# A change to a kernel

A Trainium2 kernel in Tile for eight cores. Each change is traced through the code before it is run; then its result is given, and at the end why.

## The inputs

From the reference program:

~~~python
D_MODEL = 1024
BATCH = 1
SEQ = 1024
DEPTH = 1
D_MIX = D_MODEL
GLA_HEADS = 4
GLA_DV = D_MIX // 2 // GLA_HEADS
GLA_DK = GLA_DV // 2
GLA_RANK = 16
GLA_GATE_TAU = 16.0
GLA_CHUNK = 64
SWA_HEADS = 8
SWA_KV_HEADS = 2
SWA_HEAD_DIM = D_MIX // 2 // SWA_HEADS
SWA_WINDOW = 128
N_EXPERTS = 32
TOP_K = 4
D_FF = D_MODEL
SWIGLU_LIMIT = 7.0
SWIGLU_ALPHA = 1.702
MOE_BLOCK = 128
NORM_EPS = 1e-5
SPLIT_SIZES = (
    GLA_HEADS * GLA_DK,
    GLA_HEADS * GLA_DK,
    GLA_HEADS * GLA_DV,
    GLA_HEADS * GLA_DV,
    GLA_RANK,
    SWA_HEADS * SWA_HEAD_DIM,
    SWA_KV_HEADS * SWA_HEAD_DIM,
    SWA_KV_HEADS * SWA_HEAD_DIM,
)
D_IN = sum(SPLIT_SIZES)
D_CAT = GLA_HEADS * GLA_DV + SWA_HEADS * SWA_HEAD_DIM
kernel_name = "hymba_gla_swa_sink_moe"
_drawn_inputs = setup_float32
def setup_float32(seed: int = 0) -> dict:
    key = jax.random.key(0)
    ks = jax.random.split(key, 20)
    f32 = jnp.float32
    def nrm(k, shape, scale):
        return jax.random.normal(k, shape, f32) * scale
    Ly = DEPTH
    return {
        "x": nrm(ks[0], (BATCH, SEQ, D_MODEL), 1.0),
        "norm1_g": 1.0 + nrm(ks[1], (Ly, D_MODEL), 0.02),
        "w_in": nrm(ks[2], (Ly, D_MODEL, D_IN), D_MODEL ** -0.5),
        "w_alpha_up": nrm(ks[3], (Ly, GLA_RANK, GLA_HEADS * GLA_DK), GLA_RANK ** -0.5),
        "b_alpha": nrm(ks[4], (Ly, GLA_HEADS * GLA_DK), 0.1) + 2.0,
        "gla_norm_g": 1.0 + nrm(ks[5], (Ly, GLA_DV), 0.02),
        "swa_sinks": nrm(ks[6], (Ly, SWA_HEADS), 0.5),
        "swa_norm_g": 1.0 + nrm(ks[7], (Ly, SWA_HEAD_DIM), 0.02),
        "w_out": nrm(ks[8], (Ly, D_CAT, D_MODEL), D_CAT ** -0.5),
        "norm2_g": 1.0 + nrm(ks[9], (Ly, D_MODEL), 0.02),
        "w_router": nrm(ks[10], (Ly, D_MODEL, N_EXPERTS), D_MODEL ** -0.5),
        "b_router": nrm(ks[11], (Ly, N_EXPERTS), 0.01),
        "w_glu": nrm(ks[12], (Ly, N_EXPERTS, D_MODEL, D_FF), D_MODEL ** -0.5),
        "b_glu": nrm(ks[13], (Ly, N_EXPERTS, D_FF), 0.01),
        "w_lin": nrm(ks[14], (Ly, N_EXPERTS, D_MODEL, D_FF), D_MODEL ** -0.5),
        "b_lin": nrm(ks[15], (Ly, N_EXPERTS, D_FF), 0.01),
        "w_down": nrm(ks[16], (Ly, N_EXPERTS, D_FF, D_MODEL), D_FF ** -0.5),
        "b_down": nrm(ks[17], (Ly, N_EXPERTS, D_MODEL), 0.01),
        "final_g": 1.0 + nrm(ks[18], (D_MODEL,), 0.02),
    }
def setup_float32(seed=0):
    import zlib
    import numpy as np
    out = dict(_drawn_inputs(seed))
    spreads = {}
    factors = {'swa_sinks': 8.0, 'b_glu': 8.0, 'b_lin': 22.288, 'b_down': 8.0, 'final_g': 8.439}
    for name, (base, spread) in spreads.items():
        noise = np.random.default_rng([zlib.crc32(name.encode()), seed]).standard_normal(out[name].shape)
        drawn = base * np.exp(spread * noise) if base else spread * noise
        out[name] = __import__('jax').numpy.asarray(drawn.astype(out[name].dtype))
    for name, factor in factors.items():
        out[name] = (out[name] * factor).astype(out[name].dtype)
    return out
def setup_inputs():
    return {k: jnp.asarray(v).astype(jnp.bfloat16) for k, v in setup_float32(0).items()}
~~~

## The kernel

This version passes the check below. Parts that the changes do not touch are left out, as marked.

~~~python
import contextlib
import numpy as np
from concourse import mybir
import concourse.bass as bass
from concourse.libnrt import PhysicalAddress, get_dma_mask_from_physical, logical_to_physical_core_id
BF = mybir.dt.bfloat16
F32 = mybir.dt.float32
FH = mybir.dt.float16
I32 = mybir.dt.int32
AF = mybir.ActivationFunctionType
OP = mybir.AluOpType
AX = mybir.AxisListType
GROUPS = [list(range(8))]
CAP = 256
WA, WB = 112, 56
EPS = 1e-5
BIG = 1e30
def input_shard_spec():
    return {}
def _core_table():
    t = np.zeros((8, 128, 16), np.float32)
    for r in range(8):
        for j in range(8):
            t[r, :, j] = 1.0 if j < r else 0.0
        t[r, :, 8] = BIG if r == 0 else 0.0
        t[r, :, 9] = float(r)
    return t
def kernel(tc, ins, outs):
    nc = tc.nc
    out = outs[0]
    PE, ACT, DVE, POOL, SP = nc.tensor, nc.scalar, nc.vector, nc.gpsimd, nc.sync
    core_d = nc.inline_tensor(_core_table(), name="coretab")
    hn_all = nc.dram_tensor("hn_all", [128, 8, 1024], FH)
    mst = [nc.dram_tensor(f"mst{i}", [8 * w, 2], F32) for i, w in enumerate((WA, WB))]
    y3 = nc.dram_tensor("y3", [8 * WB, 512], BF)
    pid = nc.partition_id()
    x = ins["x"]
    with contextlib.ExitStack() as st_:
# ... lines 39 to 43 left out
        def P(shape, dt, name):
            return sb0.tile(shape, dt, name=name)
        def T(shape, dt, name):
            return sb.tile(shape, dt, name=name)
        def PS(shape, dt=F32, name="ps"):
            return pp.tile(shape, dt, name=name, tag="ps")
        def after(i, j):
            tc.add_manual_dep(i.ins, j.ins.name, mybir.DependencyInfo(mybir.DependencyClass.Sync, mybir.DependencyReason.DATA))
        def order(i, j):
            tc.add_manual_dep(i.ins, j.ins.name, mybir.DependencyInfo(mybir.DependencyClass.NoSync, mybir.DependencyReason.DATA))
        def W(name):
            return wp.tile([128, 8, 1024], BF, name=name, tag="we", bufs=7)
# ... lines 56 to 61 left out
        wA, wS, wVR, wo = W("wA"), W("wS"), W("wVR"), W("wo")
# ... lines 63 to 83 left out
        sinks = T([128, 8], BF, "sinks")
# ... lines 85 to 102 left out
        ORDER = [(k, e) for e in range(4) for k in "gld"]
        def load_w(*idx, gates={}):
            todo = []
            for i in idx:
                kind, e = ORDER[i]
                t = wt[kind, e] = W(f"we{i}")
                src = ins[{"g": "w_glu", "l": "w_lin", "d": "w_down"}[kind]][0, bass.ds(pid * 4 + e, 1)].rearrange("o (c p) f -> (o p) c f", p=128)
                todo += [(q // 8, i, q % 8, t, src) for q in range(16)]
            for n, (h, i, k, t, src) in enumerate(sorted(todo, key=lambda v: v[:3])):
                d = SP.dma_start(out=t[:, k, h * 512:(h + 1) * 512], in_=src[:, k, h * 512:(h + 1) * 512])
                if n in gates:
                    after(d, gates[n])
# ... lines 115 to 128 left out
        ident, tri, ones = (P([128, 128], BF, n) for n in ("ident", "tri", "ones"))
        cmask = T([128, 128], BF, "cmask")
        idh = P([128, 128], FH, "idh")
        DVE.tensor_scalar(out=idh[:], in0=ij[:, 0:128], scalar1=0.0, scalar2=None, op0=OP.is_equal)
        DVE.tensor_scalar(out=ident[:], in0=ij[:, 0:128], scalar1=0.0, scalar2=None, op0=OP.is_equal)
        ident, idh, tri, ones, cmask = ident[:], idh[:], tri[:], ones[:], cmask[:]
        nhalf = P([128, 8], F32, "nhalf")
        DVE.memset(nhalf[:], -0.5)
        junk = P([128, 1024], BF, "junk")
        junk2 = T([128, 1024], BF, "junk2")
        def rms_rstd(ss, n, name, w=1):
            ms = P([128, w], F32, name + "_ms")
            DVE.tensor_scalar(out=ms[:], in0=ss, scalar1=1.0 / n, scalar2=EPS, op0=OP.mult, op1=OP.add)
            r = P([128, w], F32, name + "_r")
            POOL.tensor_tensor(out=r[:], in0=ms[:], in1=nhalf[:, 0:w], op=OP.pow)
            return r
# ... lines 145 to 147 left out
        DVE.scalar_tensor_tensor(out=junk2[:, 0:512], in0=xo[:, 512:1024], scalar=1.0, in1=xo[:, 512:1024], op0=OP.mult, op1=OP.mult,
                                 accum_out=ssx[:, 1:2])
        DVE.tensor_tensor(out=ssx[:, 0:1], in0=ssx[:, 0:1], in1=ssx[:, 1:2], op=OP.add)
        rx = rms_rstd(ssx[:, 0:1], 1024, "n1a")
        u = sb.tile([128, 1024], FH, name="u", tag="u", bufs=1)
        DVE.tensor_scalar(out=u[:, 0:512], in0=xo[:, 0:512], scalar1=rx[:], scalar2=None, op0=OP.mult)
        ACT.activation(u[:, 512:1024], xo[:, 512:1024], AF.Copy, scale=rx[:])
        vec = P([128, 128], F32, "vec")
# ... lines 156 to 158 left out
        def u_transposes(u, w, mid=None):
            tp = [PS([128, 4, 128], FH) for _ in range(2)]
            for k in range(8):
                PE.transpose(tp[k // 4][:, k % 4, :], u[:, k * 128:(k + 1) * 128], idh)
            if mid is not None:
                mid()
            DVE.tensor_tensor(out=uT[:, 0:4, w * 128:(w + 1) * 128], in0=tp[0][:],
                              in1=n1[:, 0:4, None].to_broadcast([128, 4, 128]), op=OP.mult)
            for k in range(4, 8):
                ACT.activation(uT[:, k, w * 128:(w + 1) * 128], tp[1][:, k - 4, :], AF.Copy, scale=n1[:, k:k + 1])
        def vectors():
            vps = PS([128, 10], BF)
            PE.transpose(vps[:], vrow[:], ident[0:10, 0:10])
            DVE.tensor_copy(vec[:, 66:76], vps[:])
        u_transposes(u, 1, vectors)
        uo = lambda k: uT[:, k, 128:256]
# ... lines 175 to 181 left out
        for hp in range(2):
# ... lines 183 to 185 left out
        for hp in range(2):
            PE.matmul(gps[:, hp, :], wau[:, hp * 128:(hp + 1) * 128], zT[:], start=True, stop=True)
        nba = T([128, 2], F32, "nba")
        DVE.tensor_scalar(out=nba[:], in0=vec[:, 74:76], scalar1=-1.0, scalar2=None, op0=OP.mult)
        spl = T([128, 2, 128], F32, "spl")
        for hp in range(2):
            ACT.activation(spl[:, hp, :], gps[:, hp, :], AF.Softplus, bias=nba[:, hp:hp + 1], scale=-1.0)
        ACT.activation(warm2[:], spl[:, 1, 0:1], AF.Exp)
        rst = T([128, 2, 2, 64], F32, "rst")
        DVE.memset(rst[:], 1.0)
        DVE.memset(rst[:, :, :, 0:1], 0.0)
        qpad = T([128, 4, 128], BF, "qpad")
        qin = T([128, 4, 128], BF, "qin")
        sq = T([128, 8, 128], FH, "sq")
        bcs = T([128, 2, 2, 64], F32, "bcs")
        f4 = lambda t: t.rearrange("p a b c -> p (a b c)")
        DVE.tensor_tensor_scan(out=f4(bcs[:]), data0=f4(rst[:]), data1=spl[:].rearrange("p a b -> p (a b)"), initial=0.0,
                               op0=OP.mult, op1=OP.add)
        eb = T([128, 2, 2, 64], F32, "eb")
        enb = T([128, 2, 2, 64], F32, "enb")
        ACT.activation(enb[:], bcs[:], AF.Exp, scale=1.0 / 16)
        eb_i = ACT.activation(eb[:], bcs[:], AF.Exp, scale=-1.0 / 16)
        sx = T([128, 2, 132], BF, "sx")
        Dc = T([128, 2, 1], F32, "Dc")
        for hp in range(2):
            for k in range(8):
                PE.matmul(qps[:, hp, :], wA[:, k, hp * 128:hp * 128 + 128], uo(k), start=k == 0, stop=k == 7)
        vps2 = PS([128, 512])
        for k in range(8):
            PE.matmul(vps2[:], uo(k), wVR[:, k, 0:512], start=k == 0, stop=k == 7)
        keT = T([128, 2, 128], BF, "keT")
        DVE.tensor_tensor(out=keT[:], in0=kps[:], in1=enb[:].rearrange("p a b c -> p a (b c)"), op=OP.mult)
        va = T([128, 512], FH, "va")
        DVE.tensor_copy(va[:], vps2[:])
        DVE.tensor_tensor(out=Dc[:], in0=eb[:, :, 0, 63:64], in1=eb[:, :, 1, 63:64], op=OP.mult)
        ktl = T([128, 2, 128], FH, "ktl")
        for hp in range(2):
            DVE.tensor_scalar(out=ktl[:, hp, 0:64], in0=keT[:, hp, 0:64], scalar1=Dc[:, hp, :], scalar2=None, op0=OP.mult)
            DVE.tensor_scalar(out=ktl[:, hp, 64:128], in0=keT[:, hp, 64:128], scalar1=eb[:, hp, 1, 63:64], scalar2=None, op0=OP.mult)
        ktp = PS([128, 2, 128], FH)
        for hp in range(2):
            PE.transpose(ktp[:, hp, :], ktl[:, hp, :], idh)
        ktn = T([128, 2, 128], FH, "ktn")
        DVE.tensor_copy(ktn[:], ktp[:])
        sps = PS([128, 2, 256])
        for hp in range(2):
            PE.matmul(sps[:, hp, :], ktn[:, hp, :], va[:, hp * 256:(hp + 1) * 256], start=True, stop=True)
        DVE.tensor_copy(sx[:, :, 128:129], Dc[:])
        DVE.tensor_tensor(out=sx[:, :, 129:130], in0=Dc[:], in1=sx[:, :, 128:129], op=OP.subtract)
        DVE.memset(sx[:, :, 130:132], 0.0)
        DVE.tensor_copy(sx[0:64, :, 0:128], sps[0:64, :, 0:128])
        ACT.activation(sx[64:128, :, 0:128], sps[64:128, :, 128:256], AF.Copy)
        sall = T([128, 8, 264], BF, "sall")
        with tc.collective(replica_groups=GROUPS, shared_outs=[sall[:]], sems=1, stream="st") as cc:
            (recv,) = cc.sems
            sxf = sx[:].rearrange("p a b -> p (a b)")
            cc.remote_dma_broadcast_einops(sall[:], sxf, remote_sem=recv, repeat="R p f -> S p R f")
            cc.wait_inc(recv, 16, acquire=[sall[:]])
        DVE.memset(qpad[:], 0.0)
        DVE.memset(qin[:], 0.0)
        DVE.memset(sq[:], 0.0)
        for hp in range(2):
            for hf in range(2):
                p0 = hf * 64
                DVE.scalar_tensor_tensor(out=qpad[p0:p0 + 64, 2 * hp + hf, :], in0=qps[p0:p0 + 64, hp, :], scalar=0.125,
                                         in1=eb[p0:p0 + 64, hp].rearrange("p a b -> p (a b)"), op0=OP.mult, op1=OP.mult)
        for hp in range(2):
            q2 = slice(2 * hp, 2 * hp + 2)
            DVE.tensor_copy(qin[:, q2, 0:64], qpad[:, q2, 0:64])
            DVE.tensor_scalar(out=qin[:, q2, 64:128], in0=qpad[:, q2, 64:128], scalar1=eb[:, hp, 0, 63:64], scalar2=None, op0=OP.mult)
        ssp = T([128, 2], F32, "ssp")
        up = sb.tile([128, 1024], FH, name="up", tag="u", bufs=1)
        after(ACT.activation(junk[:], xp[:], AF.Square, accum_out=ssp[:, 0:1]), eb_i)
        rp_ = rms_rstd(ssp[:, 0:1], 1024, "n1b")
        DVE.tensor_scalar(out=up[:], in0=xp[:], scalar1=rp_[:], scalar2=None, op0=OP.mult)
        for j in range(4):
# ... lines 262 to 268 left out
        DVE.tensor_scalar(out=cmask, in0=ij[:, 0:128], scalar1=0.0, scalar2=None, op0=OP.is_ge)
# ... lines 270 to 273 left out
        At = T([128, 4, 128], FH, "At")
        DVE.tensor_tensor(out=At[:], in0=aps_[:], in1=cmask[:, None, :].to_broadcast([128, 4, 128]), op=OP.mult)
# ... lines 276 to 278 left out
        kT = T([128, 256], FH, "kT")
        ACT.activation(kT[:], kp[:], AF.Copy)
        rel = T([128, 256], F32, "rel")
        DVE.tensor_scalar(out=rel[:], in0=ij[:], scalar1=-1.0, scalar2=128.0, op0=OP.mult, op1=OP.add)
        m1 = T([128, 256], F32, "m1")
        DVE.tensor_scalar(out=m1[:], in0=rel[:], scalar1=0.0, scalar2=BIG, op0=OP.is_lt, op1=OP.mult)
        DVE.tensor_tensor(out=m1[:], in0=m1[:], in1=rel[:], op=OP.add)
        DVE.tensor_scalar(out=rel[:], in0=rel[:], scalar1=127.5, scalar2=BIG, op0=OP.is_gt, op1=OP.mult)
        relb = T([128, 256], BF, "relb")
        DVE.tensor_tensor(out=relb[:], in0=m1[:], in1=rel[:], op=OP.add)
        DVE.tensor_scalar(out=relb[:, 0:128], in0=relb[:, 0:128], scalar1=core[:, 8:9], scalar2=None, op0=OP.add)
        bias = T([128, 8, 256], BF, "bias")
        for h in range(8):
            DVE.tensor_scalar(out=bias[:, h, :], in0=relb[:], scalar1=-(2.0 ** -(h + 1)), scalar2=None, op0=OP.mult)
        vp = PS([128, 2, 128])
        for w in range(2):
            for k in range(8):
                PE.matmul(vp[:, w, :], uT[:, k, w * 128:(w + 1) * 128], wS[:, k, 640:768], start=k == 0, stop=k == 7)
        vb = T([128, 2, 128], FH, "vb")
        ACT.activation(vb[:], vp[:], AF.Copy)
        vps = PS([128, 74], BF)
        PE.transpose(vps[:], vrb[:], ident[0:74, 0:74])
        DVE.tensor_copy(vec[:, 0:66], vps[:, 0:66])
        n2c = P([128, 8], F32, "n2c")
        DVE.tensor_copy(n2c[:], vps[:, 66:74])
        mx = T([128, 8], F32, "mx")
        nm = T([128, 8], F32, "nm")
        den = T([128, 8], F32, "den")
        es = T([128, 8], F32, "es")
        pr = T([128, 8, 256], FH, "pr")
        def softmax(b):
            b2 = slice(2 * b, 2 * b + 2)
            sp_ = PS([128, 2, 256])
            for i in range(2):
                h = 2 * b + i
                PE.matmul(sp_[:, i, :], sq[:, h, :], kT[:], start=True, stop=False)
                PE.matmul(sp_[:, i, :], ident, bias[:, h, :], start=False, stop=True)
            ri = DVE.tensor_reduce(out=mx[:, b2], in_=sp_[:], axis=AX.X, op=OP.max)
            if b == 2:
                after(ri, sfx_i)
            DVE.tensor_tensor(out=mx[:, b2], in0=mx[:, b2], in1=sinks[:, b2], op=OP.max)
            DVE.tensor_scalar(out=nm[:, b2], in0=mx[:, b2], scalar1=-1.0, scalar2=None, op0=OP.mult)
            for i in range(2):
                h = 2 * b + i
                ACT.activation(pr[:, h, :], sp_[:, i, :], AF.Exp, bias=nm[:, h:h + 1], accum_out=den[:, h:h + 1])
        softmax(0)
        softmax(1)
        sal = sall[:].rearrange("p r (a b) -> p r a b", a=2)
        dm = T([128, 8, 2], F32, "dm")
        mk = core[:, 0:8][:, :, None].to_broadcast([128, 8, 2])
        DVE.tensor_tensor(out=dm[:], in0=sal[:, :, :, 128], in1=sal[:, :, :, 129], op=OP.add)
        DVE.scalar_tensor_tensor(out=dm[:], in0=dm[:], scalar=-1.0, in1=mk, op0=OP.add, op1=OP.mult)
        DVE.tensor_scalar(out=dm[:], in0=dm[:], scalar1=1.0, scalar2=None, op0=OP.add)
        sfx = T([128, 8, 2], F32, "sfx")
        DVE.memset(sfx[:], 1.0)
        for j in range(5, -1, -1):
            DVE.tensor_tensor(out=sfx[:, j, :], in0=sfx[:, j + 1, :], in1=dm[:, j + 1, :], op=OP.mult)
        sfx_i = DVE.tensor_tensor(out=sfx[:], in0=sfx[:], in1=mk, op=OP.mult)
        softmax(2)
        softmax(3)
        DVE.tensor_tensor(out=es[:], in0=sinks[:], in1=mx[:], op=OP.subtract)
        ACT.activation(es[:], es[:], AF.Exp)
        rp = PS([128, 512])
        for k in range(8):
            PE.matmul(rp[:], uo(k), wVR[:, k, 512:1024], start=k == 0, stop=k == 7)
        sg = T([128, 512], F32, "sg")
        ACT.activation(sg[:], rp[:], AF.Tanh, scale=0.5)
        dg = T([128, 7, 2, 128], FH, "dg")
        for hp in range(2):
            for j in range(7):
                di = (POOL if j in (2, 5) else DVE).tensor_scalar(out=dg[:, j, hp, :], in0=idh, scalar1=sfx[:, j, hp:hp + 1], scalar2=None, op0=OP.mult)
        sip = PS([128, 2, 128])
        for hp in range(2):
            for j in range(7):
                PE.matmul(sip[:, hp, :], dg[:, j, hp, :], sal[:, j, hp, 0:128], start=j == 0, stop=j == 6)
        Sb = T([128, 2, 128], BF, "Sb")
        DVE.tensor_copy(Sb[:], sip[:])
        si_ = DVE.tensor_scalar(out=sg[:], in0=sg[:], scalar1=0.5, scalar2=0.5, op0=OP.mult, op1=OP.add)
        after(si_, di)
        DVE.tensor_tensor(out=sg[:], in0=sg[:], in1=rp[:], op=OP.mult)
        oa = PS([128, 4, 128])
        for h in range(4):
            PE.matmul(oa[:, h, :], At[:, h, :], va[:, h * 128:(h + 1) * 128], start=True, stop=False)
            PE.matmul(oa[:, h, :], qin[:, h, :], Sb[:, h // 2, :], start=False, stop=True)
        cat = T([128, 1024], FH, "cat")
        cT = T([128, 8, 128], FH, "cT")
        ssa = T([128, 4], F32, "ssa")
        for h in range(4):
            ACT.activation((junk2 if h % 2 else junk)[:, h * 128:(h + 1) * 128], oa[:, h, :], AF.Square, accum_out=ssa[:, h:h + 1])
        ra = rms_rstd(ssa[:], 128, "na", 4)
        cpg = PS([128, 4, 128], FH)
        for h in range(4):
            DVE.scalar_tensor_tensor(out=cat[:, h * 128:(h + 1) * 128], in0=oa[:, h, :], scalar=ra[:, h:h + 1],
                                     in1=sg[:, h * 128:(h + 1) * 128], op0=OP.mult, op1=OP.mult)
            PE.transpose(cpg[:, h, :], cat[:, h * 128:(h + 1) * 128], idh)
        ACT.activation(cT[:, 0:4, :], cpg[:], AF.Copy, scale=vec[:, 64:65])
        hps = [PS([128, 512]) for _ in range(2)]
        def out_proj(k0, k1):
            for nh in range(2):
                for k in range(k0, k1):
                    PE.matmul(hps[nh][:], cT[:, k, :], wo[:, k, nh * 512:(nh + 1) * 512], start=k == 0, stop=k == 7)
        ede = T([128, 8], F32, "ede")
        pT = T([128, 16, 128], FH, "pT")
        ssb = T([128, 8], F32, "ssb")
        on2 = T([128, 8, 64], F32, "on2")
        rb = T([128, 8], F32, "rb")
        after(DVE.tensor_tensor(out=den[:], in0=den[:], in1=es[:], op=OP.add), di)
        DVE.scalar_tensor_tensor(out=ede[:], in0=den[:], scalar=64.0 * EPS, in1=den[:], op0=OP.mult, op1=OP.mult)
        opsl, h4s = [], [slice(0, 4), slice(4, 8)]
        for b in range(2):
            tp = [PS([128, 4, 128], FH) for _ in range(2)]
            for i in range(8):
                hh = b * 8 + i
                PE.transpose(tp[i // 4][:, i % 4, :], pr[:, hh // 2, (hh % 2) * 128:(hh % 2) * 128 + 128], idh)
            DVE.tensor_copy(pT[:, b * 8:b * 8 + 4, :], tp[0][:])
            if b:
                ACT.activation(pT[:, b * 8 + 4:b * 8 + 8, :], tp[1][:], AF.Copy)
            else:
                DVE.tensor_copy(pT[:, b * 8 + 4:b * 8 + 8, :], tp[1][:])
            ops = PS([128, 4, 64])
            for i in range(4):
                for w in range(2):
                    PE.matmul(ops[:, i, :], pT[:, 2 * (4 * b + i) + w, :], vb[:, w, b * 64:(b + 1) * 64], start=w == 0, stop=w == 1)
            opsl.append(ops)
            h4 = h4s[b]
            ACT.activation(on2[:, h4, :], ops[:], AF.Square)
            DVE.tensor_reduce(out=ssb[:, h4], in_=on2[:, h4, :], axis=AX.X, op=OP.add)
            DVE.tensor_tensor(out=ssb[:, h4], in0=ssb[:, h4], in1=ede[:, h4], op=OP.add)
            DVE.tensor_scalar(out=ssb[:, h4], in0=ssb[:, h4], scalar1=1.0 / 64, scalar2=None, op0=OP.mult)
            POOL.tensor_tensor(out=rb[:, h4], in0=ssb[:, h4], in1=nhalf[:, 0:4], op=OP.pow)
        out_proj(0, 4)
        for b in range(2):
            DVE.tensor_tensor(out=cat[:, 512 + b * 256:768 + b * 256].rearrange("p (h f) -> p h f", h=4), in0=opsl[b][:],
                              in1=rb[:, h4s[b], None].to_broadcast([128, 4, 64]), op=OP.mult)
            cps = PS([128, 2, 128], FH)
            for k in range(2):
                c0 = 512 + b * 256 + k * 128
                PE.transpose(cps[:, k, :], cat[:, c0:c0 + 128], idh)
            ACT.activation(cT[:, 4 + 2 * b:6 + 2 * b, :], cps[:], AF.Copy, scale=vec[:, 65:66])
            if b == 0:
                out_proj(4, 6)
        DVE.tensor_scalar(out=tri, in0=ij[:, 0:128], scalar1=0.0, scalar2=None, op0=OP.is_gt)
        DVE.memset(ones, 1.0)
        DVE.tensor_scalar(out=blc[:], in0=vec[:, 32:64], scalar1=1.0, scalar2=None, op0=OP.add)
        itk = P([128, 128], FH, "itk")
        POOL.iota(itk[:], [[8, 128]], base=0, channel_multiplier=0, allow_small_or_imprecise_dtypes=True)
        iota1 = P([128, 2, 128], BF, "iota1")
        POOL.iota(iota1[:], [[128, 2], [1, 128]], base=1, channel_multiplier=0, allow_small_or_imprecise_dtypes=True)
        rbase = P([128, 4, 8], F32, "rbase")
        POOL.iota(rbase[:, 0:3, :], [[0, 3], [WA, 8]], base=-2048, channel_multiplier=0, allow_small_or_imprecise_dtypes=True)
        POOL.iota(rbase[:, 3, :], [[WB, 8]], base=-2048 - WB, channel_multiplier=0, allow_small_or_imprecise_dtypes=True)
        tokf = P([128, 8], F32, "tokf")
        POOL.iota(tokf[:], [[1, 8]], base=0, channel_multiplier=8, allow_small_or_imprecise_dtypes=True)
        val = P([128, 4, 8, 3], FH, "val")
        DVE.tensor_copy(val[:, :, :, 1], tokf[:, None, :].to_broadcast([128, 4, 8]))
        rst8 = P([128, 4, 8], F32, "rst8")
        DVE.memset(rst8[:], 1.0)
# ... lines 436 to 440 left out
        DVE.tensor_tensor(out=trim[:], in0=tri, in1=ones, op=OP.subtract)
# ... lines 442 to 446 left out
        POOL.tensor_scalar(out=xr[:], in0=xo[:], scalar1=rx[:], scalar2=None, op0=OP.mult)
        erx = T([128, 1], F32, "erx")
        DVE.scalar_tensor_tensor(out=erx[:], in0=rx[:], scalar=EPS, in1=rx[:], op0=OP.mult, op1=OP.mult)
        wrn = T([128, 8, 32], FH, "wrn")
        DVE.tensor_tensor(out=wrn[:], in0=wrt, in1=n2c[:, :, None].to_broadcast([128, 8, 32]), op=OP.mult)
        htp = [PS([128, 4, 128], FH) for _ in range(2)]
        for nh in range(2):
# ... lines 454 to 463 left out
        after(DVE.tensor_tensor(out=hxg[:, 0:512], in0=h1x[:, 0:512], in1=n2b[:, 0:512], op=OP.mult), hT_i)
        ms2 = T([128, 2], F32, "ms2")
        r2 = T([128, 1], F32, "r2")
        DVE.tensor_scalar(out=ms2[:, 0:1], in0=ss2[:, 0:1], scalar1=1.0 / 1024, scalar2=erx[:], op0=OP.mult, op1=OP.add)
        mi = DVE.scalar_tensor_tensor(out=ms2[:, 1:2], in0=ss2[:, 1:2], scalar=1.0 / 1024, in1=ms2[:, 0:1], op0=OP.mult, op1=OP.add)
        POOL.tensor_tensor(out=r2[:], in0=ms2[:, 1:2], in1=nhalf[:, 0:1], op=OP.pow)
        after(DVE.tensor_tensor(out=hxg[:, 512:1024], in0=h1x[:, 512:1024], in1=n2b[:, 512:1024], op=OP.mult), mi)
# ... lines 471 to 477 left out
        def send_hn(half):
            rows = slice(32, 128) if half else slice(0, 32)
            hn_cc.remote_dma_broadcast_einops(hn_all[rows, :, :], hnb[rows, :], remote_sem=hn_cc.sems[half], repeat="R p f -> S p R f")
# ... lines 481 to 485 left out
        DVE.scalar_tensor_tensor(out=lg[:], in0=lp[:], scalar=r2[:], in1=brt[:], op0=OP.mult, op1=OP.add)
# ... lines 487 to 496 left out
        DVE.tensor_scalar(out=nmx[:], in0=m8[:, 0:1], scalar1=-1.0, scalar2=None, op0=OP.mult)
# ... lines 498 to 500 left out
        DVE.scalar_tensor_tensor(out=eg[:], in0=eg[:], scalar=1.0, in1=mko[:], op0=OP.mult, op1=OP.mult, accum_out=sge[:])
        DVE.reciprocal(sge[:], sge[:])
        G = P([128, 32], F32, "G")
        DVE.tensor_scalar(out=G[:], in0=eg[:], scalar1=sge[:], scalar2=None, op0=OP.mult)
        Gb = P([128, 32], FH, "Gb")
        Gb_i = DVE.tensor_copy(Gb[:], G[:])
        for nh in range(2):
# ... lines 508 to 510 left out
        for q, t in ((2, mall[:]), (0, hn_all[0:32, :, :]), (1, hn_all[32:128, :, :]), (3, gall[:])):
            hn_cc.wait_inc(hn_cc.sems[q], 16, acquire=[t])
        hn_cm.__exit__(None, None, None)
        at_cm.__exit__(None, None, None)
# ... lines 515 to 523 left out
        DVE.tensor_tensor_scan(out=fl(cum[:]), data0=fl(rst8[:]), data1=fl(msk[:]), initial=0.0, op0=OP.mult, op1=OP.add)
# ... lines 525 to 531 left out
        def windows():
            DVE.tensor_copy(shf[:, 1, :], msk[:, 0, :])
            DVE.tensor_tensor(out=shf[:, 2, :], in0=msk[:, 0, :], in1=msk[:, 1, :], op=OP.add)
            PE.matmul(psw[:, 0, :], tri, fl(msk[:]), start=True, stop=False)
            PE.matmul(psw[:, 0, :], ones, fl(shf[:]), start=False, stop=True)
            PE.matmul(psw[:, 1, 0:4], ones, cum[:, :, 7], start=True, stop=True)
            DVE.tensor_tensor(out=fl(wr[:]), in0=psw[:, 0, :], in1=fl(rbase[:]), op=OP.add)
            DVE.scalar_tensor_tensor(out=val[:, :, :, 0], in0=psw[:, 0, :].rearrange("p (a b) -> p a b", b=8), scalar=float(WA),
                                     in1=wr[:], op0=OP.is_lt, op1=OP.mult)
            DVE.tensor_scalar(out=cnf[:], in0=psw[:, 1, 0:4], scalar1=float(CAP), scalar2=1.0, op0=OP.min, op1=OP.max)
            DVE.tensor_copy(cni[:], cnf[:])
        BL = [(0, 128), (128, CAP - 128)]
# ... lines 544 to 552 left out
        def send_meta(e):
            for b, (s0, sn) in enumerate(BL):
                ph = e // 3
                i = POOL.indirect_dma_start(out=mst[ph][:, :], out_offset=bass.IndirectOffsetOnAxis(ap=sidx[e, b], axis=0),
                                            in_=meta[e][0:sn, b, :], in_offset=None, bounds_check=8 * (WB if ph else WA) - 1, oob_is_err=False)
                for q in mdone.setdefault(ph, []):
                    tc.declare_no_dep(i.ins, q.ins, reason="the window rows of two row blocks are disjoint")
                mdone[ph].append(i)
        meta = {}
        def expert_idx(e):
            Pm = sb.tile([128, 8, CAP], BF, name=f"Pm{e}", tag="Pm", bufs=2)
            ip = PS([128, 2, 3])
            for r in range(8):
                pop[e, r] = DVE.tensor_scalar(out=Pm[:, r, :].rearrange("p (a b) -> p a b", b=128), in0=iota1[:], scalar1=posm[:, e, r:r + 1],
                                  scalar2=None, op0=OP.is_equal)
            def count_mm(o, c0, c1):
                for b, (s0, sn) in enumerate(BL):
                    for r in range(8):
                        PE.matmul(o[0:sn, b, c0:c1], Pm[:, r, s0:s0 + sn], val[:, e, r, c0:c1], start=r == 0, stop=r == 7)
# ... lines 572 to 576 left out
            for b, (s0, sn) in enumerate(BL):
                gidx[e, b], sidx[e, b] = gi[0:sn, b:b + 1], si[0:sn, b:b + 1]
                t = sb.tile([128, 1024], FH, name=f"xg{e}{b}", tag="xg", bufs=6)
# ... lines 580 to 590 left out
        def expert_x(e):
            xt = sb.tile([128, 8, CAP], BF, name=f"xt{e}", tag="xt", bufs=2)
            for b, (s0, sn) in enumerate(BL):
                tp = [PS([128, 4, 128], FH) for _ in range(2)]
                for k in range(8):
                    PE.transpose(tp[k // 4][:, k % 4, :], xg[e, b][:, k * 128:(k + 1) * 128], idh)
                ACT.activation(xt[:, 0:4, s0:s0 + sn], tp[0][:], AF.Copy)
                DVE.tensor_copy(xt[:, 4:8, s0:s0 + sn], tp[1][:])
            xT[e] = xt
        reg = {}
        gi_i = {}
        def load_counts(nm_, eng):
            for j in range(4):
                v = eng.value_load(cni[0:1, j:j + 1])
                q = eng.shape_register(j)
                eng.move_shape([q], [[(1, v)]])
                reg[nm_, j] = q
# ... lines 608 to 643 left out
        def down_last(e):
# ... lines 645 to 647 left out
            def back(dc):
                if dc % 4 == 0:
                    ty[dc // 4] = [PS([128, 4, 128], BF) for _ in range(2)]
                for b, (s0, sn) in enumerate(BL):
                    PE.transpose(ty[dc // 4][b][:, dc % 4, :], yt[:, dc, s0:s0 + 128], ident)
            def emit(h):
                for b, (s0, sn) in enumerate(BL):
                    y = sb.tile([128, 4, 128], BF, name=f"yl{h}{b}", tag="y", bufs=4)
# ... lines 656 to 665 left out
            def mm(yp, dc, f0, f1):
                for f in range(f0, f1):
                    PE.matmul(dyn(yp[:, 0:CAP], "pe", e), wd[:, f, dc * 128:(dc + 1) * 128], dyn(hid[:, f, :], "pe", e),
                              start=f == 0, stop=f == 7)
# ... lines 670 to 690 left out
        def down(e):
            wd, hid, yt = wt["d", e], hids[e], yts[0]
            ty = []
            def back(dc):
                if dc == 0:
                    ty.extend(PS([128, 8, 128], BF) for _ in range(2))
                for b, (s0, sn) in enumerate(BL):
                    PE.transpose(ty[b][:, dc, :], yt[:, dc, s0:s0 + 128], ident)
            def mm(yp, dc, f0, f1):
                for f in range(f0, f1):
                    PE.matmul(dyn(yp[:, 0:CAP], "pe", e), wd[:, f, dc * 128:(dc + 1) * 128], dyn(hid[:, f, :], "pe", e),
                              start=f == 0, stop=f == 7)
# ... lines 703 to 721 left out
            for b in (0, 1):
                s0, sn = BL[b]
                y = sb.tile([128, 8, 128], BF, name=f"y{e}{b}", tag="y", bufs=4)
# ... lines 725 to 733 left out
        def exchange(dst, srcs, a, b, name, behind=()):
            with tc.collective(replica_groups=GROUPS, shared_outs=dst, sems=len(dst), stream=name) as cc:
                for d, src, sem in zip(dst, srcs, cc.sems):
                    cc.remote_dma_broadcast_einops(d, src, remote_sem=sem, rearrange="R (S a b) d -> S (R b) a d", sizes={"S": 8, "a": a, "b": b})
                    for j in behind:
                        order(cc.last_trigger, j)
                for d, sem in zip(dst, cc.sems):
                    cc.wait_inc(sem, 16, acquire=[d])
        hb = [T([128, 8, CAP], BF, f"hid{i}") for i in range(2)]
        for e in range(4):
# ... lines 744 to 746 left out
        for e in range(4):
# ... lines 748 to 770 left out
            if e == 0:
# ... lines 772 to 792 left out
                GT = T([32, 128], FH, "GT")
                DVE.tensor_copy(GT[:], gtp[:])
                mr = [T([128, 7, 2], F32, "mr0"), T([112, 4, 2], F32, "mr1")]
                with tc.collective(replica_groups=GROUPS, shared_outs=[mr[0][:], mr[1][:]], sems=2, stream="mt") as cc:
# ... lines 797 to 799 left out
                    for ph in range(2):
                        cc.wait_inc(cc.sems[ph], 16, acquire=[mr[ph][:]])
            if e == 2:
                sc = T([128, 11, 128], FH, "sc")
# ... lines 804 to 863 left out
        for nh in range(2):
# ... lines 865 to 868 left out
        for nh in range(2):
# ... lines 870 to 876 left out
        for nh in range(2):
# ... lines 878 to 880 left out
        DVE.tensor_tensor(out=hg[:, hs[0]], in0=h1[:, hs[0]], in1=fgb[:, hs[0]], op=OP.mult)
        DVE.tensor_scalar(out=ms3[:, 0:1], in0=ss3[:, 0:1], scalar1=1.0 / 1024, scalar2=EPS, op0=OP.mult, op1=OP.add)
        mi = DVE.scalar_tensor_tensor(out=ms3[:, 1:2], in0=ss3[:, 1:2], scalar=1.0 / 1024, in1=ms3[:, 0:1], op0=OP.mult, op1=OP.add)
        POOL.tensor_tensor(out=r3[:], in0=ms3[:, 1:2], in1=nhalf[:, 0:1], op=OP.pow)
        after(DVE.tensor_tensor(out=hg[:, hs[1]], in0=h1[:, hs[1]], in1=fgb[:, hs[1]], op=OP.mult), mi)
        ACT.activation(fo[:, hs[0]], hg[:, hs[0]], AF.Copy, scale=r3[:])
        DVE.tensor_scalar(out=fo[:, hs[1]], in0=hg[:, hs[1]], scalar1=r3[:], scalar2=None, op0=OP.mult)
        SP.dma_start(out=out[0, 0:128], in_=fo[:])
        with tc.collective(replica_groups=GROUPS, shared_outs=[fall[:]], sems=2, stream="fin") as cc:
            for arm in tc.SwitchCoreId([mybir.EngineType.Pool], n=128):
# ... lines 891 to 895 left out
                if r == 0:
                    cc.wait_entry_barrier(synchronizes=[])
                else:
                    cc.remote_dma(fall[:, r, :], fo[:], remote_sem=cc.sems[r // 4], pid=pa.pnc, routing_id=pa.rid, dma_engine_mask=lanes(r))
                if r == 0:
                    for g in range(2):
                        cc.wait_inc(cc.sems[g], sum(bin(lanes(q)).count("1") for q in range(4 * g, 4 * g + 4) if q), acquire=[fall[:, 4 * g:4 * g + 4, :]])
        for a, b in ((1, 4), (4, 8)):
            SP.dma_start(out=out[0, a * 128:b * 128].rearrange("(r p) f -> p r f", p=128), in_=fall[:, a:b, :])
~~~

## The check

Each version is built for the chip and then run in the instruction-level simulator with its race detector on. The run must end, and the outputs must be finite and agree with the reference within bounds. A version can fail by a data race, a semaphore race, a deadlock, NaN or inf, wrong values, a read of memory that it has not written, or a refusal by the build. The simulator fills memory that was never written with NaN and refuses most reads of bytes that still belong to an earlier tile. Tile gives a tile its slot at its first write; tiles of one tag take their slots in the order in which the code first writes them, while other ready work may be reordered; a deadlock over slots is found when the kernel is built. The race detector takes semaphore waits and drains, with what follows from them, as order. Queue order serves between TensorE's matmuls and transposes, except in the row-tile case below; on another engine it does not order a compute instruction's write after an earlier compute instruction's read, whatever the distance. It also counts as data races, when nothing orders them, two engines on one PSUM bank and 32-partition quadrant, reads included; two matmuls from different row tiles of one tiling mode into one bank and quadrant; and two Pool instructions in which different Q7 cores both read or both write the same 16 partitions, the cores being counted from each operand's start partition. A wait on an engine's compute instruction covers its earlier compute instructions. Most reads of SBUF or PSUM bytes last written under another tensor's name are refused, padding included.

## Change 1, to the kernel above

~~~diff
--- before.py
+++ after.py
@@ -205,8 +205,10 @@
         enb = T([128, 2, 2, 64], F32, "enb")
         ACT.activation(enb[:], bcs[:], AF.Exp, scale=1.0 / 16)
         eb_i = ACT.activation(eb[:], bcs[:], AF.Exp, scale=-1.0 / 16)
-        sx = T([128, 2, 132], BF, "sx")
-        Dc = T([128, 2, 1], F32, "Dc")
+        sx32 = T([128, 2, 66], F32, "sx")
+        sx = sx32[:].bitcast(BF)
+        Dc = sx32[:, :, 64:65]
+        DVE.memset(sx32[:, :, 65:66], 0.0)
         for hp in range(2):
             for k in range(8):
                 PE.matmul(qps[:, hp, :], wA[:, k, hp * 128:hp * 128 + 128], uo(k), start=k == 0, stop=k == 7)
@@ -217,10 +219,10 @@
         DVE.tensor_tensor(out=keT[:], in0=kps[:], in1=enb[:].rearrange("p a b c -> p a (b c)"), op=OP.mult)
         va = T([128, 512], FH, "va")
         DVE.tensor_copy(va[:], vps2[:])
-        DVE.tensor_tensor(out=Dc[:], in0=eb[:, :, 0, 63:64], in1=eb[:, :, 1, 63:64], op=OP.mult)
+        DVE.tensor_tensor(out=Dc, in0=eb[:, :, 0, 63:64], in1=eb[:, :, 1, 63:64], op=OP.mult)
         ktl = T([128, 2, 128], FH, "ktl")
         for hp in range(2):
-            DVE.tensor_scalar(out=ktl[:, hp, 0:64], in0=keT[:, hp, 0:64], scalar1=Dc[:, hp, :], scalar2=None, op0=OP.mult)
+            DVE.tensor_scalar(out=ktl[:, hp, 0:64], in0=keT[:, hp, 0:64], scalar1=sx32[:, hp, 64:65], scalar2=None, op0=OP.mult)
             DVE.tensor_scalar(out=ktl[:, hp, 64:128], in0=keT[:, hp, 64:128], scalar1=eb[:, hp, 1, 63:64], scalar2=None, op0=OP.mult)
         ktp = PS([128, 2, 128], FH)
         for hp in range(2):
@@ -230,17 +232,15 @@
         sps = PS([128, 2, 256])
         for hp in range(2):
             PE.matmul(sps[:, hp, :], ktn[:, hp, :], va[:, hp * 256:(hp + 1) * 256], start=True, stop=True)
-        DVE.tensor_copy(sx[:, :, 128:129], Dc[:])
-        DVE.tensor_tensor(out=sx[:, :, 129:130], in0=Dc[:], in1=sx[:, :, 128:129], op=OP.subtract)
-        DVE.memset(sx[:, :, 130:132], 0.0)
         DVE.tensor_copy(sx[0:64, :, 0:128], sps[0:64, :, 0:128])
         ACT.activation(sx[64:128, :, 0:128], sps[64:128, :, 128:256], AF.Copy)
-        sall = T([128, 8, 264], BF, "sall")
-        with tc.collective(replica_groups=GROUPS, shared_outs=[sall[:]], sems=1, stream="st") as cc:
+        sall32 = T([128, 8, 132], F32, "sall")
+        sall = sall32[:].bitcast(BF)
+        with tc.collective(replica_groups=GROUPS, shared_outs=[sall], sems=1, stream="st") as cc:
             (recv,) = cc.sems
-            sxf = sx[:].rearrange("p a b -> p (a b)")
-            cc.remote_dma_broadcast_einops(sall[:], sxf, remote_sem=recv, repeat="R p f -> S p R f")
-            cc.wait_inc(recv, 16, acquire=[sall[:]])
+            sxf = sx.rearrange("p a b -> p (a b)")
+            cc.remote_dma_broadcast_einops(sall, sxf, remote_sem=recv, repeat="R p f -> S p R f")
+            cc.wait_inc(recv, 16, acquire=[sall])
         DVE.memset(qpad[:], 0.0)
         DVE.memset(qin[:], 0.0)
         DVE.memset(sq[:], 0.0)
@@ -301,120 +301,158 @@
         DVE.tensor_copy(vec[:, 0:66], vps[:, 0:66])
         n2c = P([128, 8], F32, "n2c")
         DVE.tensor_copy(n2c[:], vps[:, 66:74])
+        class Keep:
+            def __init__(self, eng):
+                self.eng = eng
+            def __getattr__(self, name):
+                f = getattr(self.eng, name)
+                return lambda *a, **k: tc.keep_in_program_order(f(*a, **k))
+        kPE, kACT, kDVE, kPOOL = (Keep(e) for e in (PE, ACT, DVE, POOL))
         mx = T([128, 8], F32, "mx")
         nm = T([128, 8], F32, "nm")
         den = T([128, 8], F32, "den")
         es = T([128, 8], F32, "es")
         pr = T([128, 8, 256], FH, "pr")
-        def softmax(b):
-            b2 = slice(2 * b, 2 * b + 2)
+        sps_ = []
+        for b in range(4):
             sp_ = PS([128, 2, 256])
+            sps_.append(sp_)
             for i in range(2):
                 h = 2 * b + i
-                PE.matmul(sp_[:, i, :], sq[:, h, :], kT[:], start=True, stop=False)
-                PE.matmul(sp_[:, i, :], ident, bias[:, h, :], start=False, stop=True)
-            ri = DVE.tensor_reduce(out=mx[:, b2], in_=sp_[:], axis=AX.X, op=OP.max)
-            if b == 2:
-                after(ri, sfx_i)
-            DVE.tensor_tensor(out=mx[:, b2], in0=mx[:, b2], in1=sinks[:, b2], op=OP.max)
-            DVE.tensor_scalar(out=nm[:, b2], in0=mx[:, b2], scalar1=-1.0, scalar2=None, op0=OP.mult)
+                kPE.matmul(sp_[:, i, :], sq[:, h, :], kT[:], start=True, stop=False)
+                kPE.matmul(sp_[:, i, :], ident, bias[:, h, :], start=False, stop=True)
+        def row_max(b):
+            b2 = slice(2 * b, 2 * b + 2)
+            kDVE.tensor_reduce(out=mx[:, b2], in_=sps_[b][:], axis=AX.X, op=OP.max)
+        def neg_max(b):
+            b2 = slice(2 * b, 2 * b + 2)
+            kDVE.tensor_tensor(out=mx[:, b2], in0=mx[:, b2], in1=sinks[:, b2], op=OP.max)
+            kDVE.tensor_scalar(out=nm[:, b2], in0=mx[:, b2], scalar1=-1.0, scalar2=None, op0=OP.mult)
+        def exps(b):
             for i in range(2):
                 h = 2 * b + i
-                ACT.activation(pr[:, h, :], sp_[:, i, :], AF.Exp, bias=nm[:, h:h + 1], accum_out=den[:, h:h + 1])
-        softmax(0)
-        softmax(1)
-        sal = sall[:].rearrange("p r (a b) -> p r a b", a=2)
-        dm = T([128, 8, 2], F32, "dm")
+                kACT.activation(pr[:, h, :], sps_[b][:, i, :], AF.Exp, bias=nm[:, h:h + 1], accum_out=den[:, h:h + 1])
+        sal = sall.rearrange("p r (a b) -> p r a b", a=2)
+        sal32 = sall32[:].rearrange("p r (a b) -> p r a b", a=2)
         mk = core[:, 0:8][:, :, None].to_broadcast([128, 8, 2])
-        DVE.tensor_tensor(out=dm[:], in0=sal[:, :, :, 128], in1=sal[:, :, :, 129], op=OP.add)
-        DVE.scalar_tensor_tensor(out=dm[:], in0=dm[:], scalar=-1.0, in1=mk, op0=OP.add, op1=OP.mult)
-        DVE.tensor_scalar(out=dm[:], in0=dm[:], scalar1=1.0, scalar2=None, op0=OP.add)
-        sfx = T([128, 8, 2], F32, "sfx")
-        DVE.memset(sfx[:], 1.0)
-        for j in range(5, -1, -1):
-            DVE.tensor_tensor(out=sfx[:, j, :], in0=sfx[:, j + 1, :], in1=dm[:, j + 1, :], op=OP.mult)
-        sfx_i = DVE.tensor_tensor(out=sfx[:], in0=sfx[:], in1=mk, op=OP.mult)
-        softmax(2)
-        softmax(3)
-        DVE.tensor_tensor(out=es[:], in0=sinks[:], in1=mx[:], op=OP.subtract)
-        ACT.activation(es[:], es[:], AF.Exp)
+        dm = T([128, 16, 2], F32, "dm")
+        p2 = T([128, 13, 2], F32, "p2")
+        p4 = T([128, 11, 2], F32, "p4")
+        p4m = T([128, 8, 2], F32, "p4m")
+        sfx = T([128, 7, 2], FH, "sfx")
+        dg = T([128, 7, 2, 128], FH, "dg")
         rp = PS([128, 512])
         for k in range(8):
-            PE.matmul(rp[:], uo(k), wVR[:, k, 512:1024], start=k == 0, stop=k == 7)
+            kPE.matmul(rp[:], uo(k), wVR[:, k, 512:1024], start=k == 0, stop=k == 7)
         sg = T([128, 512], F32, "sg")
-        ACT.activation(sg[:], rp[:], AF.Tanh, scale=0.5)
-        dg = T([128, 7, 2, 128], FH, "dg")
+        DVE.memset(dm[:, 8:16, :], 1.0)
+        row_max(0)
+        neg_max(0)
+        exps(0)
+        kDVE.scalar_tensor_tensor(out=dm[:, 0:8, :], in0=sal32[:, :, :, 64], scalar=-1.0, in1=mk, op0=OP.add, op1=OP.mult)
+        row_max(1)
+        kDVE.tensor_scalar(out=dm[:, 0:8, :], in0=dm[:, 0:8, :], scalar1=1.0, scalar2=None, op0=OP.add)
+        kDVE.tensor_tensor(out=mx[:, 2:4], in0=mx[:, 2:4], in1=sinks[:, 2:4], op=OP.max)
+        kDVE.tensor_tensor(out=p2[:], in0=dm[:, 1:14, :], in1=dm[:, 2:15, :], op=OP.mult)
+        kDVE.tensor_scalar(out=nm[:, 2:4], in0=mx[:, 2:4], scalar1=-1.0, scalar2=None, op0=OP.mult)
+        exps(1)
+        kACT.activation(sg[:], rp[:], AF.Tanh, scale=0.5)
+        kDVE.tensor_tensor(out=p4[:], in0=p2[:, 0:11, :], in1=p2[:, 2:13, :], op=OP.mult)
+        kDVE.tensor_tensor(out=p4m[:], in0=p4[:, 0:8, :], in1=mk, op=OP.mult)
+        kDVE.tensor_tensor(out=sfx[:], in0=p4m[:, 0:7, :], in1=p4[:, 4:11, :], op=OP.mult)
+        for hp in range(2):
+            kDVE.tensor_tensor(out=dg[:, :, hp, :], in0=idh[:, None, :].to_broadcast([128, 7, 128]),
+                               in1=sfx[:, :, hp, None].to_broadcast([128, 7, 128]), op=OP.mult)
+        row_max(2)
+        neg_max(2)
+        exps(2)
+        row_max(3)
+        neg_max(3)
+        exps(3)
+        kDVE.tensor_tensor(out=es[:], in0=sinks[:], in1=mx[:], op=OP.subtract)
+        kACT.activation(es[:], es[:], AF.Exp)
+        sip = PS([128, 2, 128])
         for hp in range(2):
             for j in range(7):
-                di = (POOL if j in (2, 5) else DVE).tensor_scalar(out=dg[:, j, hp, :], in0=idh, scalar1=sfx[:, j, hp:hp + 1], scalar2=None, op0=OP.mult)
-        sip = PS([128, 2, 128])
-        for hp in range(2):
-            for j in range(7):
-                PE.matmul(sip[:, hp, :], dg[:, j, hp, :], sal[:, j, hp, 0:128], start=j == 0, stop=j == 6)
+                kPE.matmul(sip[:, hp, :], dg[:, j, hp, :], sal[:, j, hp, 0:128], start=j == 0, stop=j == 6)
         Sb = T([128, 2, 128], BF, "Sb")
-        DVE.tensor_copy(Sb[:], sip[:])
-        si_ = DVE.tensor_scalar(out=sg[:], in0=sg[:], scalar1=0.5, scalar2=0.5, op0=OP.mult, op1=OP.add)
-        after(si_, di)
-        DVE.tensor_tensor(out=sg[:], in0=sg[:], in1=rp[:], op=OP.mult)
+        kDVE.tensor_copy(Sb[:], sip[:])
         oa = PS([128, 4, 128])
         for h in range(4):
-            PE.matmul(oa[:, h, :], At[:, h, :], va[:, h * 128:(h + 1) * 128], start=True, stop=False)
-            PE.matmul(oa[:, h, :], qin[:, h, :], Sb[:, h // 2, :], start=False, stop=True)
+            kPE.matmul(oa[:, h, :], At[:, h, :], va[:, h * 128:(h + 1) * 128], start=True, stop=False)
+            kPE.matmul(oa[:, h, :], qin[:, h, :], Sb[:, h // 2, :], start=False, stop=True)
+        kDVE.tensor_scalar(out=sg[:], in0=sg[:], scalar1=0.5, scalar2=0.5, op0=OP.mult, op1=OP.add)
+        kDVE.tensor_tensor(out=sg[:], in0=sg[:], in1=rp[:], op=OP.mult)
         cat = T([128, 1024], FH, "cat")
         cT = T([128, 8, 128], FH, "cT")
         ssa = T([128, 4], F32, "ssa")
         for h in range(4):
-            ACT.activation((junk2 if h % 2 else junk)[:, h * 128:(h + 1) * 128], oa[:, h, :], AF.Square, accum_out=ssa[:, h:h + 1])
-        ra = rms_rstd(ssa[:], 128, "na", 4)
-        cpg = PS([128, 4, 128], FH)
-        for h in range(4):
-            DVE.scalar_tensor_tensor(out=cat[:, h * 128:(h + 1) * 128], in0=oa[:, h, :], scalar=ra[:, h:h + 1],
-                                     in1=sg[:, h * 128:(h + 1) * 128], op0=OP.mult, op1=OP.mult)
-            PE.transpose(cpg[:, h, :], cat[:, h * 128:(h + 1) * 128], idh)
-        ACT.activation(cT[:, 0:4, :], cpg[:], AF.Copy, scale=vec[:, 64:65])
-        hps = [PS([128, 512]) for _ in range(2)]
-        def out_proj(k0, k1):
-            for nh in range(2):
-                for k in range(k0, k1):
-                    PE.matmul(hps[nh][:], cT[:, k, :], wo[:, k, nh * 512:(nh + 1) * 512], start=k == 0, stop=k == 7)
+            kACT.activation((junk2 if h % 2 else junk)[:, h * 128:(h + 1) * 128], oa[:, h, :], AF.Square, accum_out=ssa[:, h:h + 1])
         ede = T([128, 8], F32, "ede")
         pT = T([128, 16, 128], FH, "pT")
         ssb = T([128, 8], F32, "ssb")
         on2 = T([128, 8, 64], F32, "on2")
         rb = T([128, 8], F32, "rb")
-        after(DVE.tensor_tensor(out=den[:], in0=den[:], in1=es[:], op=OP.add), di)
-        DVE.scalar_tensor_tensor(out=ede[:], in0=den[:], scalar=64.0 * EPS, in1=den[:], op0=OP.mult, op1=OP.mult)
         opsl, h4s = [], [slice(0, 4), slice(4, 8)]
-        for b in range(2):
+        def pr_transposes(b):
             tp = [PS([128, 4, 128], FH) for _ in range(2)]
             for i in range(8):
                 hh = b * 8 + i
-                PE.transpose(tp[i // 4][:, i % 4, :], pr[:, hh // 2, (hh % 2) * 128:(hh % 2) * 128 + 128], idh)
-            DVE.tensor_copy(pT[:, b * 8:b * 8 + 4, :], tp[0][:])
-            if b:
-                ACT.activation(pT[:, b * 8 + 4:b * 8 + 8, :], tp[1][:], AF.Copy)
-            else:
-                DVE.tensor_copy(pT[:, b * 8 + 4:b * 8 + 8, :], tp[1][:])
+                kPE.transpose(tp[i // 4][:, i % 4, :], pr[:, hh // 2, (hh % 2) * 128:(hh % 2) * 128 + 128], idh)
+            return tp
+        def values(b):
             ops = PS([128, 4, 64])
             for i in range(4):
                 for w in range(2):
-                    PE.matmul(ops[:, i, :], pT[:, 2 * (4 * b + i) + w, :], vb[:, w, b * 64:(b + 1) * 64], start=w == 0, stop=w == 1)
+                    kPE.matmul(ops[:, i, :], pT[:, 2 * (4 * b + i) + w, :], vb[:, w, b * 64:(b + 1) * 64], start=w == 0, stop=w == 1)
             opsl.append(ops)
-            h4 = h4s[b]
-            ACT.activation(on2[:, h4, :], ops[:], AF.Square)
-            DVE.tensor_reduce(out=ssb[:, h4], in_=on2[:, h4, :], axis=AX.X, op=OP.add)
-            DVE.tensor_tensor(out=ssb[:, h4], in0=ssb[:, h4], in1=ede[:, h4], op=OP.add)
-            DVE.tensor_scalar(out=ssb[:, h4], in0=ssb[:, h4], scalar1=1.0 / 64, scalar2=None, op0=OP.mult)
-            POOL.tensor_tensor(out=rb[:, h4], in0=ssb[:, h4], in1=nhalf[:, 0:4], op=OP.pow)
+        tp = pr_transposes(0)
+        kDVE.tensor_copy(pT[:, 0:4, :], tp[0][:])
+        kDVE.tensor_copy(pT[:, 4:8, :], tp[1][:])
+        values(0)
+        kACT.activation(on2[:, 0:4, :], opsl[0][:], AF.Square)
+        msa = T([128, 4], F32, "msa")
+        ra = T([128, 4], F32, "ra")
+        kDVE.tensor_scalar(out=msa[:], in0=ssa[:], scalar1=1.0 / 128, scalar2=EPS, op0=OP.mult, op1=OP.add)
+        kPOOL.tensor_tensor(out=ra[:], in0=msa[:], in1=nhalf[:, 0:4], op=OP.pow)
+        tp = pr_transposes(1)
+        kDVE.tensor_copy(pT[:, 8:12, :], tp[0][:])
+        kACT.activation(pT[:, 12:16, :], tp[1][:], AF.Copy)
+        values(1)
+        kDVE.tensor_tensor(out=den[:], in0=den[:], in1=es[:], op=OP.add)
+        kACT.activation(on2[:, 4:8, :], opsl[1][:], AF.Square)
+        kDVE.tensor_reduce(out=ssb[:, 0:4], in_=on2[:, 0:4, :], axis=AX.X, op=OP.add)
+        kDVE.scalar_tensor_tensor(out=ede[:], in0=den[:], scalar=64.0 * EPS, in1=den[:], op0=OP.mult, op1=OP.mult)
+        cpg = PS([128, 4, 128], FH)
+        def gla_cat(h):
+            kDVE.scalar_tensor_tensor(out=cat[:, h * 128:(h + 1) * 128], in0=oa[:, h, :], scalar=ra[:, h:h + 1],
+                                      in1=sg[:, h * 128:(h + 1) * 128], op0=OP.mult, op1=OP.mult)
+            kPE.transpose(cpg[:, h, :], cat[:, h * 128:(h + 1) * 128], idh)
+        def swa_ms(h4):
+            kDVE.tensor_tensor(out=ssb[:, h4], in0=ssb[:, h4], in1=ede[:, h4], op=OP.add)
+            kDVE.tensor_scalar(out=ssb[:, h4], in0=ssb[:, h4], scalar1=1.0 / 64, scalar2=None, op0=OP.mult)
+        gla_cat(0)
+        gla_cat(1)
+        kDVE.tensor_reduce(out=ssb[:, 4:8], in_=on2[:, 4:8, :], axis=AX.X, op=OP.add)
+        swa_ms(slice(0, 8))
+        kPOOL.tensor_tensor(out=rb[:], in0=ssb[:], in1=nhalf[:], op=OP.pow)
+        gla_cat(2)
+        gla_cat(3)
+        kACT.activation(cT[:, 0:4, :], cpg[:], AF.Copy, scale=vec[:, 64:65])
+        hps = [PS([128, 512]) for _ in range(2)]
+        def out_proj(k0, k1):
+            for nh in range(2):
+                for k in range(k0, k1):
+                    kPE.matmul(hps[nh][:], cT[:, k, :], wo[:, k, nh * 512:(nh + 1) * 512], start=k == 0, stop=k == 7)
         out_proj(0, 4)
         for b in range(2):
-            DVE.tensor_tensor(out=cat[:, 512 + b * 256:768 + b * 256].rearrange("p (h f) -> p h f", h=4), in0=opsl[b][:],
-                              in1=rb[:, h4s[b], None].to_broadcast([128, 4, 64]), op=OP.mult)
+            kDVE.tensor_tensor(out=cat[:, 512 + b * 256:768 + b * 256].rearrange("p (h f) -> p h f", h=4), in0=opsl[b][:],
+                               in1=rb[:, h4s[b], None].to_broadcast([128, 4, 64]), op=OP.mult)
             cps = PS([128, 2, 128], FH)
             for k in range(2):
                 c0 = 512 + b * 256 + k * 128
-                PE.transpose(cps[:, k, :], cat[:, c0:c0 + 128], idh)
-            ACT.activation(cT[:, 4 + 2 * b:6 + 2 * b, :], cps[:], AF.Copy, scale=vec[:, 65:66])
+                kPE.transpose(cps[:, k, :], cat[:, c0:c0 + 128], idh)
+            kACT.activation(cT[:, 4 + 2 * b:6 + 2 * b, :], cps[:], AF.Copy, scale=vec[:, 65:66])
             if b == 0:
                 out_proj(4, 6)
         DVE.tensor_scalar(out=tri, in0=ij[:, 0:128], scalar1=0.0, scalar2=None, op0=OP.is_gt)
~~~

### Trace

1. Hunks in order.
 - Hunk 1: `sx` becomes a BF view of `sx32` [128,2,66] F32. `Dc` becomes column 64 of it, and column 65 is memset.
 - Hunk 2: the `Dc` product writes into `sx32`, and `ktl` takes `sx32[:, hp, 64:65]` as its scalar.
 - Hunk 3: the high/residual split of `Dc` goes. `sall` becomes a BF view of `sall32` [128,8,132] F32, used in the collective with semaphore `recv`.
 - Hunk 4: `Keep` wrappers are added and softmax is split into stages. The suffix product becomes a tree (`dm` 16 wide, `p2`, `p4`, `p4m`, `sfx` FH). `dg` is built by two DVE products, and attention, `rb` and `out_proj` are reordered. PSUM tag "ps" is taken in a new order.

2. Layout of the message. One row of `sx32` per `hp` is 66*4 = 264 bytes, and 132 BF is also 264 bytes. F32 column 64 is bytes 256 to 259, which is BF columns 128 and 129. Column 65 is BF 130 and 131. The state goes to BF 0:128, bytes 0 to 255, so nothing overlaps.
 The whole message is 2*132 = 264 BF, matching `sall` at 8*264 BF. Its view `sall32` is 8*132 F32, the same 4224 bytes. The `a=2` split gives b=132 for `sal` and b=66 for `sal32`. Column 64 of the latter is the sender's F32 `Dc`.

3. Does the broadcast read an unwritten byte? BF 0:128 on partitions 0 to 63 comes from `DVE.tensor_copy(sx[0:64, :, 0:128], ...)`, and on 64 to 127 from the ACT copy. Column 64 comes from `out=Dc` over all partitions, and column 65 from `DVE.memset(sx32[:, :, 65:66], 0.0)`. All four are issued ahead of the collective and belong to the one tile `sx`, so every byte has a writer under that name.

4. Could F32 halves moved as BF be a NaN? The low half of an arbitrary F32 can have BF exponent bits all ones. The DMA has BF on both sides, hence no cast. The arithmetic readers take `sal[..., 0:128]` as BF and `sal32[..., 64]` as F32; none reads BF 129 as a number. The bits arrive intact and the value used is a finite product of exponentials. A check that looked at a copied bit pattern as BF would object; no printed line shows such a check. This stays a residual risk.

5. Receive ordering. `cc.wait_inc(recv, 16, acquire=[sall])` acquires all 8*264 BF, which are the bytes that `sal32` reads. The broadcast still names `remote_sem=recv`, with one semaphore and one wait. The increment and its target are unchanged, and the new F32 reader uses the same tile, so its order comes from the acquire.

6. The suffix tree. The old code gives sfx[j] = dm[j+1]*...*dm[6], times mk[j]. Here `dm[:, 0:8]` is (D-1)*mk + 1, and entries 8 to 15 are 1.0.
 - `p2[i]` = dm[i+1]*dm[i+2] for i = 0..12, reading dm up to 14.
 - `p4[i]` = p2[i]*p2[i+2] = dm[i+1..i+4] for i = 0..10, reading p2 up to 12.
 - `sfx[j]` = p4[j]*mk[j]*p4[j+4] = mk[j]*dm[j+1..j+8] for j = 0..6, reading p4 4 to 10.

 For j=0 that is dm[1..8], for j=3 dm[4..11], and for j=6 dm[7..14]. dm[7] is 1 on every rank, since j=7 is never below r, and entries from 8 on are 1. All three equal the old result. Slices 1:14 and 2:15 have 13 entries, 0:11 and 2:13 have 11, and 4:11 has 7.

7. Does FH in `sfx` lose accuracy? The old `dg` was already FH and was formed from an F32 `sfx` times 1. Now the rounding to FH happens one step earlier, and multiplying by 0 or 1 is exact. Operands `idh[:, None, :]` and `sfx[:, :, hp, None]` broadcast to [128,7,128], and the output `dg[:, :, hp, :]` has that shape. Each of the 14 blocks is written before `sip` reads it. Everything is SBUF starting at partition 0, so the quadrant hazard for two-input Vector instructions in the Trainium skill's VectorE page does not arise.

8. PSUM slots under forced order. First writes run: four `sps_`, `rp`, `sip`, `oa`, two `tp`, `ops`, two `tp`, `ops`, `cpg`, two `hps`, `cps`, `cps`.
 The pool's `bufs` is on an unprinted line, and the memory has 8 banks. At `rp`, five of these are live, since earlier tiles such as `vp`, `vps` and `qps` have their readers above. At `sip`, all four `exps` lie earlier in program order, so live are `rp` and `sip`. At the first `tp` pair: `rp` is finished with after the `sg` multiply, leaving `oa` and two `tp`. At the second pair: `oa`, `ops0` and two `tp`. At `cps` for b=0: `ops1`, two `hps` and `cps`, with `cpg` consumed by the `cT` copy just above. The peak is five or six, and every release a first write needs precedes it in the code.

9. Can program order on an engine cycle with data? Each kept instruction consumes only results produced above it. `exps(0)` follows `neg_max(0)`, the `dm` step follows the collective, Tanh follows `rp`, `sip` follows `dg`, `gla_cat(0)` follows `ra`, and the Pool `rb` follows `swa_ms`. The removed `after(ri, sfx_i)`, `after(si_, di)` and the one on `den` were scheduling edges; the printed remainder has no other use of `di`, `si_` or `sfx_i`. Edges that all point forward leave no cycle.

10. Races among reordered accesses. `mx[:, 2:4]` goes reduce, max with sinks, then the `nm` scale, with `dm` work interleaved on other tiles. `es` reads `mx` after all four maxima. `sps_[b]` is read by DVE and then by ACT, the latter needing `nm`. `oa` is read by ACT squares and then by DVE, which needs `ra` through `ssa`. `opsl[b]` is squared on ACT, and the later DVE read needs `rb`, which follows from `on2`. `rp` is read by Tanh on ACT, then the DVE `sg` multiply needs the Tanh result. Each of these ACT and DVE pairs on a bank therefore has a data chain, and these are tracked tile accesses for which Tile emits semaphores.

11. Values of the reordered tail. `swa_ms(slice(0, 8))` works on both halves after both reductions, and `rb[:]` uses `nhalf[:]` [128,8], shapes equal. `msa` and `ra` repeat `rms_rstd` with n=128 and width 4. `ede` is read after `den` has had `es` added. `pT` blocks 0:4, 4:8, 8:12 and 12:16 are each filled before the `values` call that reads them. `out_proj` still covers 0..3 and 4..5; k=6,7 fall in lines left out.

12. Operands and space. In the changed lines Pool touches only `msa`, `ra`, `ssb`, `rb` and `nhalf`, all SBUF. The F32 scalar `sx32[:, hp, 64:65]` is [128,1]. Growth is a few hundred bytes, offset partly by the dropped `Dc` and the smaller `sfx`.

13. Weighing: no step reached a fault. The riskiest new access is the F32 read `sal32[:, :, :, 64]` of bytes sent as BF. It is closed by the byte layout of step 2 and by `acquire=[sall]`. Doubt remains over a finiteness check on the copied BF pattern and over the builder's handling of the program-order wrapper. The forecast is that the version passes.

Verdict before the run: it passes the check (chance of passing: 72 in 100).

### Result

The version produced NaN or inf.

~~~text
concourse.bass_interp.WorkerFailure: Worker process crashed during simulation: 5 (exit code 1)
Worker 5 raised bass_rust.NonfiniteError: sx_335 has 1 nan elements, 0.002959280303030303%
~~~

## Trying a fix

Step 4 found it. On worker 5, `sx_335` has 1 nan of 128*264 = 33792 BF elements, the printed 0.002959%: `sxf` exposes the low half of `Dc` in BF column 128. The broadcast must name F32 elements at both ends, whose exponents come from finite high halves.

~~~diff
--- before.py
+++ after.py
@@ -237,9 +237,9 @@
         sall32 = T([128, 8, 132], F32, "sall")
         sall = sall32[:].bitcast(BF)
-        with tc.collective(replica_groups=GROUPS, shared_outs=[sall], sems=1, stream="st") as cc:
+        with tc.collective(replica_groups=GROUPS, shared_outs=[sall32[:]], sems=1, stream="st") as cc:
             (recv,) = cc.sems
-            sxf = sx.rearrange("p a b -> p (a b)")
-            cc.remote_dma_broadcast_einops(sall, sxf, remote_sem=recv, repeat="R p f -> S p R f")
-            cc.wait_inc(recv, 16, acquire=[sall])
+            sxf = sx32[:].rearrange("p a b -> p (a b)")
+            cc.remote_dma_broadcast_einops(sall32[:], sxf, remote_sem=recv, repeat="R p f -> S p R f")
+            cc.wait_inc(recv, 16, acquire=[sall32[:]])
         DVE.memset(qpad[:], 0.0)
         DVE.memset(qin[:], 0.0)
~~~

Viewed as F32, `Dc` is finite, column 65 is zero, and each pair of finite state values takes its exponent from the finite upper BF value, so no element is NaN. The 528 bytes per partition, the semaphore and the count of 16 stay. `sal` still reads the same tile through BF. The main risk is a later fault in the reordered attention, which the stop in the broadcast hid. Chance of passing: 85 in 100.

The patched version passed the check.

The run confirms that naming F32 operands in the collective ends the NaN report; the patched version was not run on a chip. The same bytes move as before, so the patch only quiets the check, and it gives up no overlap and no part of the change. The try's "must name F32 elements" is too strong: `I32` operands would also hold no NaN, untested. Changing source and destination separately was not tested either.

## Why change 1 failed

The rule is that finiteness is judged at the dtype of the access, not of the tile. It comes from the element count in the message and from the patched version, which passed. That the broadcast is the access follows from the code and the run: the other BF accesses through `sx` are writes to 0:128, and the patch alters only the operands of the collective.

Before the change, `DVE.tensor_copy(sx[:, :, 128:129], Dc[:])` and the `subtract` into column 129 wrote BF numbers, a rounded value and its residual, so no element was a slice of mantissa bits.

On a chip the copy has equal dtypes on both sides and moves bytes, and `sal32` reads the F32 back, so only the checker objects.

The trace in hindsight. Step 4 raised the suspicion and then set it aside with "no printed line shows such a check". The check lists NaN or inf as a failure apart from wrong values and does not limit it to the outputs. Asking only which arithmetic reads BF 129 assumed that a DMA source is not judged, and by step 2's layout the low half is BF 128, while BF 129 is the finite high half. Counting 128*2 nearly arbitrary low halves per core, at about 1 in 256 each, over eight cores would have made a NaN very likely. Step 13 then left the place as doubt.

Step 3 is sound: its four writes cover every byte of the message. Step 8's peak of five or six stands: with the second `tp` pair and its `ops`, `oa`, `ops0`, two `tp` and `ops1` make five; the failure did not turn on it.

To carry over. When F32 data is sent through a BF bitcast view, check each access, DMA sources included, at the dtype of its operand: the low half of an arbitrary F32 can be a BF NaN to the simulator's finiteness check.
